# A change to a kernel

A Trainium2 kernel in raw Bass. Each change is traced through the code before it is run; then its result is given, and at the end why.

## The inputs

From the reference program:

~~~python
D_MODEL = 1024
BATCH = 1
SEQ = 512
DEPTH = 2
N_MIXERS = 2
N_A_LAYERS = (DEPTH + 1) // 2
N_B_LAYERS = DEPTH // 2
RMS_EPS = 1e-6
LRU_WIDTH = D_MODEL
LRU_HEADS = 4
LRU_BLOCK = LRU_WIDTH // LRU_HEADS
CONV_WIDTH = 4
LRU_C = 8.0
RWKV_HEAD = 64
RWKV_HEADS = D_MODEL // RWKV_HEAD
DECAY_LORA = 64
AAA_LORA = 64
GATE_LORA = 128
RWKV_GN_EPS = 64e-5
MEM_LEN = 256
MEM_HEADS = 4
MEM_HEAD_DIM = D_MODEL // MEM_HEADS
D_FF = 4 * D_MODEL
DEPTH_2 = 1
N_MEM = 256
EPS = 1e-6
HEAD_DIM = 64
DIL_PATTERNS = ((128, 1), (512, 4), (2048, 16))
N_GROUPS = len(DIL_PATTERNS)
ATTN_SLOTS = 4
ATTN_HEADS = N_GROUPS * ATTN_SLOTS
ATTN_WIDTH = ATTN_HEADS * HEAD_DIM
ATTN_OUT = ATTN_SLOTS * HEAD_DIM
ROT_DIM = HEAD_DIM // 4
ROPE_THETA = 500000.0
CONV_WIDTH_2 = 768
CONV_K = 3
MEM_HEAD_DIM_2 = 128
MEM_WIDTH = MEM_HEADS * MEM_HEAD_DIM_2
N_BRANCH = 3
IN_COLS = sum(IN_SIZES)
IN_SPLITS = tuple(int(c) for c in np.cumsum(IN_SIZES)[:-1])
N_EXPERT_GROUPS = 4
EXPERTS_PER_GROUP = 8
def setup_inputs(seed=0):
    out = dict(first_inputs(seed))
    for name, value in second_inputs(seed + 1).items():
        if name != "x":
            out[name + "_2"] = value
    return out
def setup_inputs(seed=0):
    import zlib
    import numpy as np
    out = dict(_drawn_inputs(seed))
    spreads = {}
    factors = {'a_gate_b': 7.372,
     'b_w1': 8.0,
     'b_w2': 8.0,
     'b_gn_b': 8.0,
     'g_mem_2': 8.0,
     'g_qn_attn_2': 8.0,
     'g_kn_attn_2': 8.0,
     'g_qn_mem_2': 8.0,
     'g_kn_mem_2': 8.0,
     'b_router_group_2': 33.897,
     'b_router_expert_2': 42.78,
     'g_ffn_2': 5.077}
    for name, (base, spread) in spreads.items():
        noise = np.random.default_rng([zlib.crc32(name.encode()), seed]).standard_normal(out[name].shape)
        drawn = base * np.exp(spread * noise) if base else spread * noise
        out[name] = __import__('jax').numpy.asarray(drawn.astype(out[name].dtype))
    for name, factor in factors.items():
        out[name] = (out[name] * factor).astype(out[name].dtype)
    return out
~~~

## The kernel

This version passes the check below. Parts that the changes do not touch are left out, as marked.

~~~python
from contextlib import ExitStack
import numpy as np
import concourse.bass as bass
from concourse import mybir
F32 = mybir.dt.float32
I32 = mybir.dt.int32
F32R = mybir.dt.float32r
U32 = mybir.dt.uint32
ALU = mybir.AluOpType
ACT = mybir.ActivationFunctionType
AX_X = mybir.AxisListType.X
P = 128
D = 1024
T = 512
DT = D // P
TT = T // P
M = 256
MT = M // P
FF = 4096
EPS = 1e-6
# ... lines 21 to 23 left out
HD = 64
# ... lines 25 to 39 left out
    cols, at = {}, 0
# ... lines 41 to 67 left out
        region, at, n = CCOL[name]
# ... lines 69 to 78 left out
    rot = np.zeros((P, P))
# ... lines 80 to 103 left out
    def __init__(self, name, src, cols, k=D, kind="chan", evac="act", w=None, rows=TT,
                 after=None, split=False):
        self.split = split
        self.name, self.src, self.cols, self.kind, self.evac = name, src, cols, kind, evac
        self.kp = min(k, P)
        self.kt = k // self.kp
# ... lines 110 to 112 left out
        self.after = after
        self.chunks, self.tiles = [], 0
        for c0 in range(0, cols, w):
# ... lines 116 to 123 left out
SHARED = {
# ... lines 125 to 135 left out
    "rwkv_chunk_by_vector": ["u_ready", "state_summed", "state_ready", "wkv_added"],
    "rwkv_chunk_products": ["u_part_done", "state_part_done", "wkv_done"],
# ... lines 138 to 147 stand in the diff
                          "token_done"],
    "routing_by_scalar": ["gained_ready", "row_root_ready", "group_exp_ready", "margin_exp_ready"],
# ... lines 150 to 159 left out
def program(nc, a, out, phases, known):
    ctx = ExitStack()
    with ctx:
        sems, given, marked = {}, {}, {}
        def sem(name):
            name = GROUP.get(name, name)
            if name not in sems:
                sems[name] = ctx.enter_context(nc.semaphore(name))
                given[name] = 0
            return sems[name]
        def mark(name, key, by=1):
            s = sem(name)
            given[GROUP.get(name, name)] += by
            assert (name, key) not in marked, (name, key)
            marked[name, key] = given[GROUP.get(name, name)]
            return s, by
        def at(name, key):
            if known is None:
                return sem(name), 1
            v = known[name, key]
            return at(*v) if isinstance(v, tuple) else (sem(name), v)
        def sb(name, shape, dt=F32):
            return ctx.enter_context(nc.sbuf_tensor(name, shape, dt))
# ... lines 183 to 188 left out
        X = sb("X", [P, DT, T])
        H, HP = both("H", [P, DT, T + 4])
        Wr, WP = both("Wr", [P, 4, SLOT])
        A, AP = both("A", [P, 7 * 8, T], 7)
# ... lines 193 to 199 left out
        SC, SCP = both("SC", [P, 6, T])
        SQ = SC[:, 0:2, :]
        TMP = SC[:, 2:4, :]
        RS = SC[:, 4, :]
# ... lines 204 to 207 left out
        small = sb("small", [P, 256])
# ... lines 209 to 217 left out
        S2 = ctx.enter_context(nc.psum_tensor("score_banks", [P, 2, T], F32))
        B6 = ctx.enter_context(nc.psum_tensor("turn_bank", [P, T], F32))
        B7 = ctx.enter_context(nc.psum_tensor("stat_bank", [P, T], F32))
        flat = Wr.rearrange("p r n -> p (r n)")
        def tile(n, k=None):
            return A[:, n, :] if k is None else A[:, n:n + k, :]
        def pc(name, j=0, n=1):
            first, _ = PCOL[name]
            return par[:, first + j:first + j + n]
        def cc(name, a0=0, n=None):
            r, first, m = CCOL[name]
            return con[r][:, first + a0:first + a0 + (m if n is None else n)]
        EPSC = {EPS: 0, 1e-24: 1, GN_EPS: 2, 1.0: 3, 0.0: 4}
        def eps_col(v):
            return eps_sb[:, EPSC[v]:EPSC[v] + 1]
        def hn(k):
            return H[:, k, 4:]
        def high(n):
            return AP[n // 8][:, n % 8, :]
# ... lines 237 to 242 left out
        ident, ones = cc("ident"), cc("ones")
        plan = []
        def lin(*args, **kw):
            plan.append(Lin(*args, **kw))
        def memory_plan(i, tag, after=None):
# ... lines 248 to 280 left out
            mlp_plan(1, "m1")
        if "C" in phases:
# ... lines 283 to 291 stand in the diff
                lin(n, wi[:, c:c + 768], 768, split=True)
            for b in range(3):
# ... lines 294 to 298 left out
        by_name, tile0, chunk0, tiles, nchunk = {}, {}, {}, [], 0
        for L in plan:
# ... lines 301 to 308 left out
        for tag in ("a0", "a1_"):
            if tag + "q" in by_name:
# ... lines 311 to 316 stand in the diff
                return a.a_gate_w[0, c[0]].rearrange("h (kt p) j -> p (h kt) j", p=P)
            return L.dram(*c)
        def last_use(L, n):
# ... lines 320 to 323 left out
            kg, c0, ww = L.chunks[n]
            t = -(-(c0 + ww) // P) - 1
            return (L.name, t) if kg == L.kt // L.kc - 1 else (L.name, t, kg)
        NU_, SIDE = 4 * TT, 3
        split_uses, split_from, run_of, split0, chunk_uses, run = [], [], [], {}, [], 0
        for L in plan:
            run += bool(L.chunks) and not L.split
            split0[L.name] = len(split_uses)
            for n in range(len(L.chunks)):
# ... lines 333 to 335 left out
                kg, c0, ww = L.chunks[n]
                for j in range(ww // P):
                    t = c0 // P + j
                    split_uses.append((L.name, t) if kg == L.kt // L.kc - 1 else (L.name, t, kg))
                    split_from.append((chunk0[L.name] + n, ww, j))
                    run_of.append(run)
# ... lines 342 to 348 stand in the diff
            slot_before.append(last_in.get(i))
            last_in[i] = s
        for name, free in (("w_o", ("rb_kept", (TT - 1, 7))), ("cx", ("masked", (NU_ - 1, 1)))):
            if name in split0:
                first = next(s for s in range(split0[name], len(split_uses)) if parts_slot[s] == 2)
                region_free[first] = free
        def weight_parts(s):
            if parts_slot[s] == 2:
                v = third_parts.rearrange("p a (k n) -> p a k n", k=8)
            else:
                v = WP[:, 2 + parts_slot[s], :].rearrange("p (a k n) -> p a k n", a=2, k=8)
            return v[:, 0], v[:, 1]
# ... lines 361 to 380 left out
        def first_highs(act, name, n=2):
            weights_high(act, split0[name] + n - 1)
# ... lines 383 to 393 left out
        def high_part(act, key, dst, src, ready, **kw):
            for r in ready:
                act.wait_ge(*at(*r))
            nc.scalar.activation(dst, src, ACT.Copy, **kw).then_inc(*mark("high_part_ready", key))
        def low_part(dve, key, dst, src, hi):
            dve.wait_ge(*at("high_part_ready", key))
            nc.vector.tensor_tensor(dst, src, hi, ALU.subtract).then_inc(
                *mark("low_part_ready", key))
# ... lines 402 to 414 left out
        def bank_for(pe, name, j):
            g = turn_of[name, j]
            if g >= 4:
                who, key = tiles[g - 4]
                pe.wait_ge(*at("products_read_by_" + who, key))
            return banks[g % 4]
# ... lines 421 to 426 left out
        def product(pe, name, rhs, ready, width=T, then=lambda t: None, **kw):
# ... lines 428 to 431 left out
            for n, (kg, c0, ww) in enumerate(L.chunks):
                w = slot_of(pe, name, n, L.kc, ww)
                for j in range(-(-ww // P)):
                    t, m = c0 // P + j, min(P, ww - j * P)
                    bank = bank_for(pe, name, t) if kg == 0 else psum_of(name, t)
                    for k in range(L.kc):
# ... lines 438 to 440 left out
                        mm = pe.matmul(bank[0:m, 0:width], w[:, k, j * P:j * P + m], rhs(kk),
                                       start=(kk == 0), stop=(kk == L.kt - 1))
                    mm.then_inc(
# ... lines 444 to 451 stand in the diff
                    then(t)
# ... lines 453 to 459 stand in the diff
                    pe.wait_ge(*at("weights_split", s))
                    bank = bank_for(pe, L.name, t) if kg == 0 else psum_of(L.name, t)
                    for k in range(L.kc):
# ... lines 463 to 465 left out
                        x_hi, x_lo = rhs(kk)
# ... lines 467 to 470 left out
                    mm.then_inc(*mark("products_done",
                                      (L.name, t) if kg == last_kg else (L.name, t, kg)))
# ... lines 473 to 478 stand in the diff
            banks_, weights = [], [weight_parts(s + t) for t in range(SIDE)]
            for k in range(L.kt):
                x_hi, x_lo = rhs(k)
                for t in range(SIDE):
                    if k == 0:
                        pe.wait_ge(*at("weights_split", s + t))
                        banks_.append(bank_for(pe, L.name, t))
                    pe.wait_ge(*at("high_part_ready", (n, k)))
                    hi, lo = weights[t]
# ... lines 488 to 491 left out
                pe.wait_ge(*at("low_part_ready", (n, k)))
# ... lines 493 to 501 left out
        def take_product(act, name, t, ahead=True):
# ... lines 503 to 513 left out
        def product_rows(pe, name, lhs, ready, then=lambda t: None):
# ... lines 515 to 529 left out
        def norm_squares(act, n, src, ready, tiles_=DT, width=T, dim=D, eps=EPS):
# ... lines 531 to 533 left out
        def norm_square(act, n, t, src, ready, width=T):
# ... lines 535 to 546 left out
        def norm_sum(pe, n, first=0, last=DT - 1, width=T):
# ... lines 548 to 556 left out
            act.wait_ge(*at("squares_summed", (n, tiles_ - 1)))
# ... lines 558 to 561 left out
        def norm_rstd(dve, n, width=T):
            dve.wait_ge(*at("root_ready", n))
            nc.vector.reciprocal(RS[:, 0:width], RS[:, 0:width]).then_inc(*mark("rstd_ready", n))
            dve.wait_ge(*at("rstd_ready", n))
        def norm_apply(dve, n, src, dst, gain, tiles_=DT, width=T):
            norm_rstd(dve, n, width)
            for t in range(tiles_):
                nc.vector.scalar_tensor_tensor(out=dst(t), in0=src(t), scalar=gain(t),
                                               in1=RS[:, 0:width], op0=ALU.mult, op1=ALU.mult).then_inc(
                    *mark("normed_ready", (n, t)))
            marked["norm_applied", n] = ("normed_ready", (n, tiles_ - 1))
# ... lines 573 to 621 left out
        def low_ready(n):
            return lambda k: [("low_part_ready", (n, k))]
# ... lines 624 to 643 left out
        def xt(t):
            return X[:, t, :]
        def arena(first):
            return lambda t: A[:, first + t, :]
        chain = [0]
        def link(dve, ins):
            chain[0] += 1
            ins.then_inc(sem("vector_step"), 1)
            dve.wait_ge(sem("vector_step"), chain[0])
        achain = [0]
        def alink(act, ins):
            achain[0] += 1
            ins.then_inc(sem("scalar_step"), 1)
            act.wait_ge(sem("scalar_step"), achain[0])
# ... lines 658 to 809 left out
        half = A.rearrange("p n (h t) -> p (n h) t", h=2)
        def memory(tag, k):
            return {"a0": H[:, k, 4:4 + M], "a1_": half[:, 64 + k, :], "c": half[:, 88 + k, :]}[tag]
        def key_tile(tag, j):
            return half[:, (108 if tag == "c" else 96) + j, :]
        def value_rows(tag, m, c0, n):
            first = 12 if tag == "c" else 52
            v = A[:, first:first + 4, :].rearrange("p (m a) t -> p m (a t)", m=2)
            return v[:, m, c0:c0 + n]
# ... lines 819 to 866 left out
        def probs(h):
            return A[:, 32 + 2 * (h % 2):34 + 2 * (h % 2), :].rearrange("p a (b m) -> p (a b) m", b=2)
        def turned(h, m):
            return A[:, 36 + 2 * (h % 2) + m, :]
        scores = S2.rearrange("p a (b m) -> p (a b) m", b=2)
# ... lines 872 to 881 left out
        def turned_act(act, tag, h, dt):
            for m in range(MT):
                act.wait_ge(*at("probs_turned", (tag, h, m)))
                if h >= 2 and m == 0:
                    act.wait_ge(*at("products_done", (tag + "ov", (h - 1) * dt - 1)))
                nc.scalar.activation(turned(h, m), (B6 if m == 0 else B7)[:, :], ACT.Copy).then_inc(
                    *mark("turned_ready", (tag, h, m)))
# ... lines 889 to 919 left out
        def scores_pe(pe, tag, h, dt):
            if h:
# ... lines 922 to 932 stand in the diff
        def probs_turn_pe(pe, tag, h):
            pe.wait_ge(*at("probs_normed", (tag, h)))
            pe.wait_ge(*at("products_read_by_act", (tag + "v", by_name[tag + "v"].tiles - 1)))
            for m in range(MT):
                if h:
                    pe.wait_ge(*at("turned_ready", (tag, h - 1, m)))
# ... lines 939 to 941 left out
                mm.then_inc(*mark("probs_turned", (tag, h, m)))
# ... lines 943 to 951 left out
        def softmax_max_dve(dve, tag, h, scale):
            m0 = 32 + 4 * (h % 2)
            dve.wait_ge(*at("scores_ready", (tag, h)))
            link(dve, nc.vector.tensor_reduce(small[:, m0:m0 + 4], scores, AX_X, ALU.max))
            nc.vector.tensor_scalar(small[:, m0:m0 + 4], small[:, m0:m0 + 4], -scale, None,
                                    ALU.mult).then_inc(*mark("row_max_ready", (tag, h)))
# ... lines 958 to 971 left out
        def attend_dve(dve, i, tag):
# ... lines 973 to 991 left out
            norm_add_parts(dve, tag + "x", arena(40),
                           lambda t: ("products_read_by_act", (tag + "o", t)), f"m{i}n", gain(i, 4), 48)
# ... lines 994 to 1049 stand in the diff
            return v.rearrange("p (r i) -> p r i", r=4)
# ... lines 1051 to 1094 stand in the diff
        def score_banks(i):
            return (BK[:, 0:2, :], BK[:, 2:4, :], S2[:, :, :])[i % 3].rearrange("p a t -> p (a t)")
# ... lines 1097 to 1102 left out
        FILLS = ((0, 4), (4, 2))
        def slot_out(i, s):
# ... lines 1105 to 1111 stand in the diff
                pe.wait_ge(*at("products_read_by_act", ("va", 11)))
                pe.wait_ge(*at("probs_ready", ("c", 3, TT - 1)))
# ... lines 1114 to 1168 left out
        def dil_out_dve(dve, i):
# ... lines 1170 to 1172 left out
            nc.vector.tensor_copy(by_class(tile(32 + s // 2)[r, :])[:, n, :], slot_out(i, s)).then_inc(
                *mark("slot_out_read", i))
        def dil_exp_act(act, i):
            c0 = 64 + 8 * (i % 3)
            act.wait_ge(*at("dil_max_ready", i))
            nc.scalar.activation(unit_scores(i), unit_scores(i), ACT.Exp,
                                 bias=small[:, c0 + 4:c0 + 5], scale=0.125,
                                 accum_out=small[:, c0 + 5:c0 + 6]).then_inc(
                *mark("dil_exp_ready", i))
        def dil_turn_act(act, i):
            for f, (k0, nk) in enumerate(FILLS):
                act.wait_ge(*at("dil_turned", (i, f)))
                if i >= 2:
                    act.wait_ge(*at("slot_out", i - 2))
                nc.scalar.activation(unit_turned(i)[:, k0 * P:(k0 + nk) * P],
# ... lines 1188 to 1196 stand in the diff
            if "B" not in phases:
                memory_squares(act, "c")
# ... lines 1199 to 1244 stand in the diff
            for b in range(3):
                for j in range(8):
                    ps = take_product(act, f"gate{b}", j)
                    if b:
                        act.wait_ge(*at("conv2_ready", 5))
# ... lines 1250 to 1254 left out
                high_part(act, ("merged", j), high(j), tile(42 + j), [("merged", j)])
# ... lines 1256 to 1259 left out
        def second_pe(pe):
            if "B" not in phases:
                norm_sum(pe, "cm", width=M)
# ... lines 1263 to 1282 stand in the diff
                if i >= 2:
# ... lines 1284 to 1290 stand in the diff
            for b in range(3):
                product(pe, f"gate{b}", hn_parts2, lambda k: [])
# ... lines 1293 to 1296 left out
            product(pe, "wout2", parts(0, 8), low_ready("merged"),
                    then=lambda t: t and router_pe(pe, t - 1))
# ... lines 1299 to 1313 stand in the diff
                if 1 <= i <= NU:
# ... lines 1315 to 1322 stand in the diff
                    dve.wait_ge(*at("products_read_by_act", (n, j)))
                link(dve, nc.vector.tensor_tensor(u, u, tile(6 + j), ALU.mult))
# ... lines 1325 to 1333 left out
            for b in range(3):
                for j in range(8):
                    dve.wait_ge(*at("products_read_by_act", (f"gate{b}", j)))
# ... lines 1337 to 1340 left out
                    if b:
                        dve.wait_ge(*at("products_read_by_dve", (f"proj{b}", j)))
                        ins = nc.vector.tensor_tensor(tile(42 + j), tile(42 + j), dst, ALU.add)
# ... lines 1344 to 1348 left out
                                low_part(dve, ("merged", j - 1), high(7 + j), tile(41 + j),
                                         high(j - 1))
            low_part(dve, ("merged", 7), high(15), tile(49), high(7))
# ... lines 1352 to 1924 left out
        def take(act, name, dst, func, bias=None, n=8, rows=P):
            for j in range(n):
                ps = take_product(act, name, j)
                kw = {} if bias is None else {"bias": pc(bias, j)}
                nc.scalar.activation(dst(j), ps[0:rows, :], func, **kw).then_inc(
                    *mark("products_read_by_act", (name, j)))
# ... lines 1931 to 1950 left out
            def square(j):
                act.wait_ge(*at("kk_raw", j))
                if j >= 2:
                    act.wait_ge(*at("kk_summed", j - 2))
                nc.scalar.activation(SQ[:, j % 2, :], tile(48 + j), ACT.Square).then_inc(
                    *mark("kk_square", j))
# ... lines 1957 to 2043 left out
        def gmask(part, n=1):
# ... lines 2045 to 2472 left out
                pe.matmul((B6, B7)[j % 2][:, :], cc("blk"), tile(Y0 + j), start=True,
                          stop=True).then_inc(*mark("y_summed", j))
# ... lines 2475 to 2551 left out
        def _(pool):
# ... lines 2553 to 2582 left out
            if "C" in phases:
                if "B" in phases:
                    pool.wait_ge(*at("products_done", ("m1down1", 7)))
                pool.dma_start(shared[:, 0:CWIDTH["C"]], a.conC).then_inc(
                    *mark("loaded_conC", 0, 16))
                if "B" not in phases:
                    pool.dma_start(half[:, 88:96, :], a.mem2T).then_inc(*mark("loaded_c", 0, 16))
                pos = a.positions_2.broadcast_to([P, T])
                pool.dma_start(tile(20).bitcast(I32), pos).then_inc(
# ... lines 2592 to 2596 left out
                pool.dma_start(BR[:, 0:4], a.b_router_group_2.broadcast_to([P, 4])).then_inc(
# ... lines 2598 to 2604 stand in the diff
                pool.wait_ge(*at("products_done", split_uses[third_uses[-1]]))
# ... lines 2606 to 2611 left out
        def _(act):
# ... lines 2613 to 2719 left out
    _, counts = build(None)
    nc, _ = build(counts)
# ... lines 2722 to 2726 left out
~~~

## The check

Each version is built for the chip and then run in the instruction-level simulator with its race detector on. The run must end, and the outputs must be finite and agree with the reference within bounds. A version can fail by a data race, a semaphore race, a deadlock, NaN or inf, wrong values, a read of memory that it has not written, or a refusal by the build. The simulator fills memory that was never written with NaN and refuses most reads of bytes that still belong to an earlier tile.

## Change 1, to the kernel above

~~~diff
--- before.py
+++ after.py
@@ -138,10 +138,11 @@
     "dilated_by_vector": ["masked", "dil_max_ready", "dil_normed", "slot_out_read"],
     "dilated_by_scalar": ["dil_exp_ready", "dil_turned_read"],
     "dilated_products": ["dil_scores_done", "dil_turned", "slot_out"],
-    "heads_by_vector": ["head_normed", "residual_free", "angle_ready", "rotated_read", "roped",
-                        "conv2_ready", "merged"],
-    "heads_by_scalar": ["head_square", "head_root", "half_sine_ready", "sine_ready"],
-    "heads_products": ["head_summed", "rotated"],
+    "heads_by_vector": ["key_normed", "residual_free", "angle_ready", "query_scale_ready",
+                        "head_scale_ready", "rotated_read", "roped", "conv2_ready", "merged"],
+    "heads_by_scalar": ["key_square", "key_root", "head_square", "head_root", "half_sine_ready",
+                        "sine_ready"],
+    "heads_products": ["key_summed", "head_summed", "rotated", "scale_spread"],
     "branches_by_act": ["branch_scaled", "projected"],
     "routing_by_vector": ["row_scale_ready", "group_shifted", "margin_ready", "choices_ready",
                           "extras_known", "rows_known", "first_places_ready", "hidden_ready",
@@ -283,9 +284,9 @@
             wi = a.w_in_2[0]
             lin("ck", a.w_mem_kv_2[0][:, 0:512], 512)
             lin("cv", a.w_mem_kv_2[0][:, 512:1024], 512, kind="row", rows=MT, w=256)
-            lin("cq", wi[:, 4608:5120], 512)
-            lin("qa", wi[:, 0:768], 768)
-            lin("ka", wi[:, 768:1536], 768)
+            lin("cq", wi[:, 4608:5120], 512, split=True)
+            lin("qa", wi[:, 0:768], 768, split=True)
+            lin("ka", wi[:, 768:1536], 768, split=True)
             lin("cov", None, 512, kind="attn", w=512)
             lin("va", wi[:, 1536:2304], 768, kind="row", rows=TT, w=256)
             for n, c in (("cx", 2304), ("cc", 3840), ("cb", 3072)):
@@ -311,6 +312,11 @@
                 q0 = tile0[tag + "q"]
                 late, first = tiles[q0 + 7], tiles[q0 + 8:q0 + 10]
                 tiles[q0 + 7:q0 + 10] = first + [late]
+        if "cov" in by_name:
+            moved = tiles[tile0["cov"]:tile0["cov"] + 4]
+            del tiles[tile0["cov"]:tile0["cov"] + 4]
+            for h in range(4):
+                tiles.insert(tile0["qa"] + 2 * h + 5 + h, moved[h])
         turn_of = {key: g for g, (_, key) in enumerate(tiles)}
         def chunk_source(L, c):
             if L.kind == "gates":
@@ -342,7 +348,8 @@
                 chunk_uses.append(("weights_split", len(split_uses) - 1))
         parts_slot, slot_before, region_free, last_in = [], [], {}, {}
         for s in range(len(split_uses)):
-            two = split_uses[s][0] in ("r", "k_", "v_")
+            two = split_uses[s][0] in ("r", "k_", "v_", "cq", "qa", "ka") or \
+                split_uses[s] in (("cx", 0), ("cx", 1))
             order_ = [i for i in range(2 if two else 3)]
             i = min(order_, key=lambda i: last_in.get(i, -1))
             parts_slot.append(i)
@@ -444,8 +451,12 @@
                         *mark("products_done", (name, t) if kg == last_kg else (name, t, kg)))
                     if kg == last_kg:
                         then(t)
-        def split_product(pe, L, rhs, ready, then, early=None):
+        def split_product(pe, L, rhs, ready, then, early=None, pair=False):
             s, last_kg = split0[L.name], L.kt // L.kc - 1
+            if pair:
+                two_together(pe, L, rhs, ready)
+                for t in range(2):
+                    then(t)
             if early:
                 side_by_side(pe, L, rhs, *early)
                 for t in range(SIDE):
@@ -453,7 +464,7 @@
             for kg, c0, ww in L.chunks:
                 for j in range(ww // P):
                     t = c0 // P + j
-                    if early and t < SIDE:
+                    if early and t < SIDE or pair and t < 2:
                         s += 1
                         continue
                     hi, lo = weight_parts(s)
@@ -473,6 +484,23 @@
                     if kg == last_kg:
                         then(t)
                     s += 1
+        def two_together(pe, L, rhs, ready):
+            s, banks_ = split0[L.name], []
+            for k in range(L.kt):
+                for r in ready(k):
+                    pe.wait_ge(*at(*r))
+                x_hi, x_lo = rhs(k)
+                for t in range(2):
+                    if k == 0:
+                        pe.wait_ge(*at("weights_split", s + t))
+                        banks_.append(bank_for(pe, L.name, t))
+                    hi, lo = weight_parts(s + t)
+                    pe.matmul(banks_[t][:, :], hi[:, k, :], x_hi, start=(k == 0), stop=False)
+                    pe.matmul(banks_[t][:, :], hi[:, k, :], x_lo, start=False, stop=False)
+                    mm = pe.matmul(banks_[t][:, :], lo[:, k, :], x_hi, start=False,
+                                   stop=(k == L.kt - 1))
+                    if k == L.kt - 1:
+                        mm.then_inc(*mark("products_done", (L.name, t)))
         def side_by_side(pe, L, rhs, n, square):
             s, k_last = split0[L.name], L.kt - 1
             assert L.kt == L.kc
@@ -922,11 +950,11 @@
                 pe.wait_ge(*at("probs_ready", (tag, h - 1, TT - 1)))
             own = tag == "c"
             pe.wait_ge(
-                *at(*(("head_normed", 3) if own else ("products_read_by_act", (tag + "k", 7)))))
+                *at(*(("key_normed", 3) if own else ("products_read_by_act", (tag + "k", 7)))))
             for q in range(TT):
                 for d in range(dt):
                     pe.wait_ge(
-                        *at(*(("head_normed", 4 + h) if own else ("products_read_by_dve", (tag + "q", h * dt + d)))))
+                        *at(*(("products_read_by_act", ("cq", h)) if own else ("products_read_by_dve", (tag + "q", h * dt + d)))))
                     mm = pe.matmul(scores[:, q, :], tile(16 + h * dt + d)[:, q * P:(q + 1) * P],
                                    key_tile(tag, h * dt + d), start=(d == 0), stop=(d == dt - 1))
             mm.then_inc(*mark("scores_ready", (tag, h)))
@@ -994,56 +1022,151 @@
         ROPE_C1, ROPE_C2 = 6.28125, 0.0019350051879882812
         ROPE_C3 = 2 * np.pi - ROPE_C1 - ROPE_C2
         MAGIC = 12582912.0
-        HNORM = [(half[:, 108 + j, :], M, "ones", P, pc("knm")) for j in range(4)] + \
-                [(tile(16 + j), T, "ones", P, pc("qnm")) for j in range(4)] + \
-                [(tile(j), T, "blk", HD, pc("qn")) for j in range(6)] + \
-                [(tile(6 + j), T, "blk", HD, pc("kn")) for j in range(6)]
-        HREADY = [("ck", j) for j in range(4)] + [("cq", j) for j in range(4)] + \
-                 [("qa", j) for j in range(6)] + [("ka", j) for j in range(6)]
-        def hnorm_act(act, lo, hi, between):
-            def square(i):
-                src, w = HNORM[i][0], HNORM[i][1]
-                act.wait_ge(*at("products_read_by_act", HREADY[i]))
-                if i >= lo + 2:
-                    act.wait_ge(*at("head_summed", i - 2))
-                elif lo == 0:
-                    act.wait_ge(*at("squares_summed", ("cn", 7)))
-                nc.scalar.activation(SQ[:, i % 2, 0:w], src, ACT.Square).then_inc(
-                    *mark("head_square", i))
-            square(lo)
-            for i in range(lo, hi):
-                if i + 1 < hi:
-                    square(i + 1)
-                between(i - lo)
-                act.wait_ge(*at("head_summed", i))
-                w = HNORM[i][1]
-                if i >= lo + 2:
-                    act.wait_ge(*at("head_normed", i - 2))
-                elif lo == 0:
-                    act.wait_ge(*at("residual_free", 0))
-                nc.scalar.activation(TMP[:, i % 2, 0:w], (B6, B7)[i % 2][:, 0:w], ACT.Sqrt,
-                                     scale=1.0 / HNORM[i][3], bias=eps_col(EPS)).then_inc(
-                    *mark("head_root", i))
-        def hnorm_pe(pe, lo, first, last):
-            for i in range(lo + first, lo + last + 1):
-                pe.wait_ge(*at("head_square", i))
-                if i >= lo + 2:
-                    pe.wait_ge(*at("head_root", i - 2))
-                elif lo == 0:
-                    pe.wait_ge(*at("root_ready", "cn"))
-                else:
-                    pe.wait_ge(*at("turned_ready", ("c", 3, MT - 1)))
-                w = HNORM[i][1]
-                pe.matmul((B6, B7)[i % 2][:, 0:w], cc(HNORM[i][2]), SQ[:, i % 2, 0:w],
-                          start=True, stop=True).then_inc(*mark("head_summed", i))
-        def hnorm_dve(dve, lo, hi):
-            for i in range(lo, hi):
-                src, w, _, _, g = HNORM[i]
-                dve.wait_ge(*at("head_root", i))
-                s = TMP[:, i % 2, 0:w]
-                link(dve, nc.vector.reciprocal(s, s))
-                nc.vector.scalar_tensor_tensor(out=src, in0=src, scalar=g, in1=s, op0=ALU.mult,
-                                               op1=ALU.mult).then_inc(*mark("head_normed", i))
+        PLAIN = [tile(n) for n in (21, 22, 23, 40, 41, 42, 43, 48)]
+        LOW2 = [high(n) for n in (28, 29, 30, 31, 50, 51, 52, 53)]
+        HSQ = [tile(46), tile(47)]
+        SINE, COSINE = tile(44), tile(45)
+        QSCALE = small[:, 96:112]
+        QSCALE_NEG = small[:, 112:128]
+        def hn_parts2(k):
+            return HP[:, k, 4:], LOW2[k]
+        def head_columns(i):
+            return (4 * i, 1) if i < 4 else (16 + 8 * (i - 4), 2)
+        def key_square_at(j):
+            return SQ[:, j // 2, (j % 2) * M:(j % 2 + 1) * M]
+        def key_squares_act(act):
+            act.wait_ge(*at("squares_summed", ("cn", 7)))
+            for j in range(4):
+                nc.scalar.activation(key_square_at(j), key_tile("c", j), ACT.Square).then_inc(
+                    *mark("key_square", j))
+        def key_sum_pe(pe, j):
+            pe.wait_ge(*at("key_square", j))
+            if j:
+                pe.wait_ge(*at("key_root", j - 1))
+            pe.matmul(B6[:, 0:M], ones, key_square_at(j), start=True, stop=True).then_inc(
+                *mark("key_summed", j))
+        def key_root_act(act, j):
+            act.wait_ge(*at("key_summed", j))
+            if j >= 2:
+                act.wait_ge(*at("key_normed", j - 2))
+            else:
+                act.wait_ge(*at("residual_free", 0))
+            nc.scalar.activation(TMP[:, j % 2, 0:M], B6[:, 0:M], ACT.Sqrt, scale=1.0 / P,
+                                 bias=eps_col(EPS)).then_inc(*mark("key_root", j))
+        def key_norm_dve(dve, j):
+            dve.wait_ge(*at("key_root", j))
+            r = TMP[:, j % 2, 0:M]
+            link(dve, nc.vector.reciprocal(r, r))
+            nc.vector.scalar_tensor_tensor(out=key_tile("c", j), in0=key_tile("c", j),
+                                           scalar=pc("knm"), in1=r, op0=ALU.mult,
+                                           op1=ALU.mult).then_inc(*mark("key_normed", j))
+        def take_head(act, i, name, j, dst, gain_, order_):
+            ps = take_product(act, name, j)
+            if i >= 2:
+                act.wait_ge(*at("head_summed", i - 2))
+            nc.scalar.activation(order_[0](HSQ[i % 2]), order_[1](ps), ACT.Square).then_inc(
+                *mark("head_square", i))
+            nc.scalar.activation(order_[0](dst), order_[1](ps), ACT.Copy, scale=gain_).then_inc(
+                *mark("products_read_by_act", (name, j)))
+        def head_sums_pe(pe, i):
+            pe.wait_ge(*at("head_square", i))
+            if i == 0:
+                pe.wait_ge(*at("root_ready", "cn"))
+            if i in (4, 10):
+                pe.wait_ge(*at("head_root", i // 6))
+            c0, n = head_columns(i)
+            for m in range(TT):
+                mm = pe.matmul(B7[:, c0 + n * m:c0 + n * m + n], HSQ[i % 2][:, m * P:(m + 1) * P],
+                               ones[:, 0:1] if n == 1 else cc("blk")[:, 0:P:HD],
+                               start=True, stop=True)
+            mm.then_inc(*mark("head_summed", i))
+        def head_scale(part):
+            return QSCALE if part == 0 else small[:, 80 + 48 * part:128 + 48 * part]
+        def head_root_act(act, part):
+            act.wait_ge(*at("head_summed", 3 + 6 * part))
+            n = 16 if part == 0 else 48
+            c0 = 0 if part == 0 else 48 * part - 32
+            nc.scalar.activation(head_scale(part), B7[:, c0:c0 + n], ACT.Sqrt,
+                                 scale=1.0 / (P if part == 0 else HD),
+                                 bias=eps_col(EPS)).then_inc(*mark("head_root", part))
+        def head_scale_dve(dve, part):
+            dve.wait_ge(*at("head_root", part))
+            r = head_scale(part)
+            if part:
+                nc.vector.reciprocal(r, r).then_inc(*mark("head_scale_ready", part))
+                return
+            link(dve, nc.vector.reciprocal(r, r))
+            link(dve, nc.vector.tensor_scalar(r, r, P ** -0.5, None, ALU.mult))
+            nc.vector.tensor_scalar(QSCALE_NEG, r, -1.0, None, ALU.mult).then_inc(
+                *mark("query_scale_ready", 0))
+        def query_scale(h, q):
+            return small[:, 96 + 4 * h + q:97 + 4 * h + q]
+        def own_max_dve(dve, h):
+            m0 = 32 + 4 * (h % 2)
+            dve.wait_ge(*at("scores_ready", ("c", h)))
+            link(dve, nc.vector.tensor_reduce(small[:, m0:m0 + 4], scores, AX_X, ALU.max))
+            nc.vector.tensor_tensor(small[:, m0:m0 + 4], small[:, m0:m0 + 4],
+                                    QSCALE_NEG[:, 4 * h:4 * h + 4], ALU.mult).then_inc(
+                *mark("row_max_ready", ("c", h)))
+        def own_exp_act(act, h):
+            act.wait_ge(*at("row_max_ready", ("c", h)))
+            if h >= 2:
+                act.wait_ge(*at("probs_turned", ("c", h - 2, 1)))
+            for q in range(TT):
+                nc.scalar.activation(probs(h)[:, q, :], scores[:, q, :], ACT.Exp,
+                                     bias=small[:, 32 + 4 * (h % 2) + q:33 + 4 * (h % 2) + q],
+                                     scale=query_scale(h, q),
+                                     accum_out=small[:, 40 + 4 * (h % 2) + q:41 + 4 * (h % 2) + q]).then_inc(
+                    *mark("probs_ready", ("c", h, q)))
+        def own_turn_pe(pe, h, m):
+            pe.wait_ge(*at("probs_normed", ("c", h)))
+            if h or m:
+                pe.wait_ge(*at("turned_ready", ("c", h - 1 + m, 1 - m)))
+            for q in range(TT):
+                mm = pe.transpose(B6[:, q * P:(q + 1) * P], probs(h)[:, q, m * P:(m + 1) * P], ident)
+            mm.then_inc(*mark("probs_turned", ("c", h, m)))
+        def own_turned_act(act, h, m):
+            act.wait_ge(*at("probs_turned", ("c", h, m)))
+            if h >= 2 and m == 0:
+                act.wait_ge(*at("products_done", ("cov", h - 2)))
+            nc.scalar.activation(turned(h, m), B6[:, :], ACT.Copy).then_inc(
+                *mark("turned_ready", ("c", h, m)))
+        def own_mix_pe(pe, h):
+            bank = bank_for(pe, "cov", h)
+            for m in range(MT):
+                pe.wait_ge(*at("turned_ready", ("c", h, m)))
+                mm = pe.matmul(bank[:, :], value_rows("c", m, h * P, P), turned(h, m),
+                               start=(m == 0), stop=(m == MT - 1))
+            mm.then_inc(*mark("products_done", ("cov", h)))
+        def own_step_pe(pe, n):
+            if n == 0:
+                head_sums_pe(pe, 2)
+                head_sums_pe(pe, 3)
+            elif n <= 11:
+                head_sums_pe(pe, 3 + n)
+            if n % 2 == 0:
+                if 2 <= n <= 8:
+                    own_turn_pe(pe, n // 2 - 1, 0)
+                if 4 <= n <= 10:
+                    own_mix_pe(pe, n // 2 - 2)
+                if n <= 6:
+                    scores_pe(pe, "c", n // 2, 1)
+            elif 3 <= n <= 9:
+                own_turn_pe(pe, n // 2 - 1, 1)
+        def own_step_act(act, n):
+            if n == 0:
+                head_root_act(act, 0)
+            if n == 7:
+                head_root_act(act, 1)
+            if n % 2 == 0:
+                if n <= 6:
+                    own_exp_act(act, n // 2)
+                if 2 <= n <= 8:
+                    own_turned_act(act, n // 2 - 1, 0)
+                if 4 <= n <= 10:
+                    mixed_act(act, "c", n // 2 - 2, 1)
+            elif 3 <= n <= 9:
+                own_turned_act(act, n // 2 - 1, 1)
         def by_class(v):
             return v.rearrange("p (i r) -> p r i", r=4)
         def class_order(v):
@@ -1051,44 +1174,61 @@
         def angles_dve(dve):
             dve.wait_ge(*at("loaded_conC", 0))
             dve.wait_ge(*at("loaded_positions", 0))
-            dve.wait_ge(*at("head_normed", 7))
-            ang, k = TMP[:, 0, :], TMP[:, 1, :]
-            link(dve, nc.vector.tensor_copy(class_order(ang),
-                                            by_class(tile(20).bitcast(I32))))
+            dve.wait_ge(*at("products_done", ("cv", 3)))
+            ang, k = SINE, COSINE
+            link(dve, nc.vector.tensor_copy(class_order(ang), by_class(tile(20).bitcast(I32))))
             link(dve, nc.vector.tensor_scalar(ang, ang, cc("inv"), None, ALU.mult))
             link(dve, nc.vector.tensor_scalar(k, ang, 1.0 / (2 * np.pi), MAGIC, ALU.mult, ALU.add))
             link(dve, nc.vector.tensor_scalar(k, k, -MAGIC, None, ALU.add))
             for c in (ROPE_C1, ROPE_C2, ROPE_C3):
                 link(dve, nc.vector.scalar_tensor_tensor(out=ang, in0=k, scalar=-c, in1=ang,
                                                          op0=ALU.mult, op1=ALU.add))
-            nc.vector.tensor_scalar(tile(19), ang, 3.1415925, -3.1415925, ALU.min, ALU.max).then_inc(
+            nc.vector.tensor_scalar(ang, ang, 3.1415925, -3.1415925, ALU.min, ALU.max).then_inc(
                 *mark("angle_ready", 0))
+        def cosines_dve(dve):
             dve.wait_ge(*at("half_sine_ready", 0))
-            link(dve, nc.vector.tensor_tensor(tile(18), tile(18), tile(18), ALU.mult))
-            link(dve, nc.vector.tensor_scalar(tile(18), tile(18), -2.0, 1.0, ALU.mult, ALU.add))
+            link(dve, nc.vector.tensor_tensor(COSINE, COSINE, COSINE, ALU.mult))
+            link(dve, nc.vector.tensor_scalar(COSINE, COSINE, -2.0, 1.0, ALU.mult, ALU.add))
         def angles_act(act):
             act.wait_ge(*at("angle_ready", 0))
-            nc.scalar.activation(tile(18), tile(19), ACT.Sin, scale=0.5).then_inc(
+            nc.scalar.activation(COSINE, SINE, ACT.Sin, scale=0.5).then_inc(
                 *mark("half_sine_ready", 0))
-            nc.scalar.activation(tile(19), tile(19), ACT.Sin).then_inc(*mark("sine_ready", 0))
-        def rope_pe(pe):
-            for i in range(12):
-                pe.wait_ge(*at("head_normed", 8 + i))
-                pe.wait_ge(*at("head_root", 19))
-                if i >= 2:
-                    pe.wait_ge(*at("rotated_read", i - 2))
-                pe.matmul((B6, B7)[i % 2][:, :], cc("rot"), tile(i), start=True, stop=True).then_inc(
-                    *mark("rotated", i))
-        def rope_dve(dve):
-            dve.wait_ge(*at("sine_ready", 0))
-            dve.wait_ge(*at("head_normed", 19))
-            for i in range(12):
-                dve.wait_ge(*at("rotated", i))
-                nc.vector.tensor_tensor(TMP[:, i % 2, :], (B6, B7)[i % 2][:, :], tile(19),
-                                        ALU.mult).then_inc(*mark("rotated_read", i))
-                link(dve, nc.vector.tensor_tensor(tile(i), tile(i), tile(18), ALU.mult))
-                nc.vector.tensor_tensor(tile(i), tile(i), TMP[:, i % 2, :], ALU.add).then_inc(
-                    *mark("roped", i))
+            alink(act, nc.scalar.activation(SINE, SINE, ACT.Sin))
+            marked["sine_ready", 0] = ("half_sine_ready", 0)
+        ROPE = (0, 2, 4, 6, 8, 10, 1, 3, 5, 7, 9, 11)
+        def rope_pe(pe, n):
+            i = ROPE[n]
+            name, j = ("qa", i) if i < 6 else ("ka", i - 6)
+            pe.wait_ge(*at("products_read_by_act", (name, j)))
+            if n >= 2:
+                pe.wait_ge(*at("rotated_read", n - 2))
+            elif n == 1:
+                pe.wait_ge(*at("head_root", 2))
+            else:
+                pe.wait_ge(*at("turned_ready", ("c", 3, 1)))
+            pe.matmul((B6, B7)[n % 2][:, :], cc("rot"), tile(i), start=True, stop=True).then_inc(
+                *mark("rotated", n))
+            pe.wait_ge(*at("head_scale_ready", 1 + (i >= 6)))
+            if n >= 2:
+                pe.wait_ge(*at("roped", n - 2))
+            else:
+                pe.wait_ge(*at("probs_ready", ("c", 3, TT - 1)))
+            for m in range(TT):
+                for e in range(2):
+                    c = 128 + 8 * i + 2 * m + e
+                    mm = pe.matmul(S2[HD * e:HD * e + HD, n % 2, m * P:(m + 1) * P],
+                                   small[:, c:c + 1].broadcast_to([P, HD]), ident,
+                                   start=True, stop=True)
+            mm.then_inc(*mark("scale_spread", n))
+        def rope_dve(dve, n):
+            t, w = tile(ROPE[n]), TMP[:, n % 2, :]
+            dve.wait_ge(*at("rotated", n))
+            nc.vector.tensor_tensor(w, (B6, B7)[n % 2][:, :], SINE, ALU.mult).then_inc(
+                *mark("rotated_read", n))
+            link(dve, nc.vector.tensor_tensor(t, t, COSINE, ALU.mult))
+            link(dve, nc.vector.tensor_tensor(t, t, w, ALU.add))
+            dve.wait_ge(*at("scale_spread", n))
+            nc.vector.tensor_tensor(t, t, S2[:, n % 2, :], ALU.mult).then_inc(*mark("roped", n))
         UNITS = [(s, n) for s in range(4) for n in range(TT)]
         VA = A[:, 12:18, :].rearrange("p a t -> p (a t)").rearrange("p (m c) -> p m c", m=TT)
         SCORES = 6 * P
@@ -1105,7 +1245,7 @@
             return score_banks(i)[64 * (s % 2):64 * (s % 2) + 64, SCORES:SCORES + P]
         def dil_scores_pe(pe, i):
             s, n = UNITS[i]
-            pe.wait_ge(*at("roped", 11))
+            pe.wait_ge(*at("roped", 5 if i < 2 else 11))
             if i >= 3:
                 pe.wait_ge(*at("masked", (i - 3, 1)))
             else:
@@ -1188,9 +1328,6 @@
                                      (B6, B7)[f][:, 0:nk * P], ACT.Copy).then_inc(
                     *mark("dil_turned_read", (i, f)))
         NU = len(UNITS)
-        LOW2 = [high(n) for n in (28, 29, 30, 31, 50, 51, 52, 53)]
-        def hn_parts2(k):
-            return HP[:, k, 4:], LOW2[k]
         def gate_tile(b, j):
             return tile((34, 0, 8)[b] + j)
         def second_act(act, prev):
@@ -1199,46 +1336,36 @@
             for j in range(4):
                 take_key(act, "c", j)
             norm_squares(act, "cn", xt, x_ready(prev))
+            key_squares_act(act)
             for j in range(4):
                 take_value(act, "c", j)
-            take(act, "cq", arena(16), ACT.Copy, n=4)
-            def take_qa(j):
-                if j < 6:
-                    ps = take_product(act, "qa", j)
-                    nc.scalar.activation(class_order(tile(j)), by_class(ps), ACT.Copy).then_inc(
-                        *mark("products_read_by_act", ("qa", j)))
-            hnorm_act(act, 0, 8, take_qa)
-            for j in range(6):
-                ps = take_product(act, "ka", j)
-                nc.scalar.activation(class_order(tile(6 + j)), by_class(ps), ACT.Copy).then_inc(
-                    *mark("products_read_by_act", ("ka", j)))
-            for h in range(4):
-                softmax_act(act, "c", h, P ** -0.5)
-                if h:
-                    turned_act(act, "c", h - 1, 1)
-                    mixed_act(act, "c", h - 1, 1)
-            turned_act(act, "c", 3, 1)
-            mixed_act(act, "c", 3, 1)
-            def take_va(j):
+            key_root_act(act, 0)
+            first_highs(act, "cq", 2)
+            for k in range(DT):
+                high_part(act, ("normed", k), HP[:, k, 4:], PLAIN[k], [("normed_ready", ("cn", k))])
+            as_is, turned_ = (lambda v: v, lambda v: v), (class_order, by_class)
+            for j in range(4):
+                take_head(act, j, "cq", j, tile(16 + j), pc("qnm"), as_is)
+                if j:
+                    key_root_act(act, j)
+                if j == 2:
+                    angles_act(act)
+            for n in range(12):
+                take_head(act, 4 + n, "qa" if n < 6 else "ka", n % 6, tile(n),
+                          pc("qn" if n < 6 else "kn"), turned_)
+                own_step_act(act, n)
+            head_root_act(act, 2)
+            for j in range(12):
                 ps = take_product(act, "va", j)
                 nc.scalar.activation(VA[:, j % TT, (j // TT) * 256:(j // TT + 1) * 256],
                                      ps[:, 0:256], ACT.Copy).then_inc(
                     *mark("products_read_by_act", ("va", j)))
-            angles_act(act)
-            hnorm_act(act, 8, 20, take_va)
             first_highs(act, "cx", 2)
             for i in range(NU + 2):
                 if i >= 2:
                     dil_turn_act(act, i - 2)
                 if i < NU:
                     dil_exp_act(act, i)
-                if i < DT:
-                    high_part(act, ("normed", i), SCP[:, i % 2, :], hn(i),
-                              [("normed_in_parts", i - 2)] if i >= 2 else [])
-                if 1 <= i <= DT:
-                    act.wait_ge(*at("low_part_ready", ("normed", i - 1)))
-                    nc.scalar.activation(HP[:, i - 1, 4:], SCP[:, (i - 1) % 2, :], ACT.Copy).then_inc(
-                        *mark("normed_in_parts", i - 1))
             act.wait_ge(*at("slot_out", NU - 1))
             for n, first in (("cx", 0), ("cc", 6), ("cb", 12)):
                 take(act, n, arena(first), ACT.Copy, n=6)
@@ -1263,20 +1390,23 @@
             keys_pe(pe, "c")
             norm_sum(pe, "cn")
             values_pe(pe, "c")
-            product(pe, "cq", hn, lambda k: [("normed_ready", ("cn", k))])
+            def between(t):
+                if t != 1:
+                    key_sum_pe(pe, max(t, 1))
+                if t == 2:
+                    head_sums_pe(pe, 0)
+                    head_sums_pe(pe, 1)
+            key_sum_pe(pe, 0)
+            product(pe, "cq", hn_parts2, low_ready("normed"), then=between, pair=True)
+            product(pe, "qa", hn_parts2, lambda k: [], then=lambda t: own_step_pe(pe, t))
+            product(pe, "ka", hn_parts2, lambda k: [], then=lambda t: own_step_pe(pe, 6 + t))
             pe.wait_ge(*at("loaded_conC", 0))
-            product(pe, "qa", hn, lambda k: [], then=lambda t: hnorm_pe(pe, 0, t, t))
-            hnorm_pe(pe, 0, 6, 7)
-            product(pe, "ka", hn, lambda k: [])
-            for h in range(5):
-                if h < 4:
-                    scores_pe(pe, "c", h, 1)
-                if h:
-                    probs_turn_pe(pe, "c", h - 1)
-                    mix_pe(pe, "c", h - 1, 1)
-            product_rows(pe, "va", lambda k, m: by_class(hn(k))[:, m, :], lambda k: [],
-                         then=lambda t: hnorm_pe(pe, 8, t, t))
-            rope_pe(pe)
+            def with_rope(t):
+                if t == 0:
+                    head_sums_pe(pe, 15)
+                rope_pe(pe, t)
+            product_rows(pe, "va", lambda k, m: by_class(PLAIN[k])[:, m, :], lambda k: [],
+                         then=with_rope)
             for i in range(NU + 2):
                 if i < NU:
                     dil_scores_pe(pe, i)
@@ -1284,7 +1414,7 @@
                     dil_mix_pe(pe, i - 2)
             pe.wait_ge(*at("slot_out_read", NU - 1))
             for n in ("cx", "cc", "cb"):
-                product(pe, n, hn_parts2, lambda k: [("normed_in_parts", k)])
+                product(pe, n, hn_parts2, lambda k: [])
             branch = (arena(32), arena(18), arena(24))
             ready = (lambda k: [("slot_out_read", NU - 1)], lambda k: [("conv2_ready", k)],
                      lambda k: [("products_read_by_act", ("cov", k))])
@@ -1299,15 +1429,30 @@
         def second_dve(dve):
             if "B" not in phases:
                 memory_norm(dve, "c")
-            norm_apply(dve, "cn", xt, hn, lambda t: pc("g_mix", t))
             nc.vector.memset(small[:, 254:255], 0.0).then_inc(*mark("residual_free", 0))
-            hnorm_dve(dve, 0, 8)
+            norm_rstd(dve, "cn")
+            for k in range(DT + 1):
+                if k < DT:
+                    nc.vector.scalar_tensor_tensor(
+                        out=PLAIN[k], in0=xt(k), scalar=pc("g_mix", k), in1=RS[:, :], op0=ALU.mult,
+                        op1=ALU.mult).then_inc(*mark("normed_ready", ("cn", k)))
+                if k:
+                    low_part(dve, ("normed", k - 1), LOW2[k - 1], PLAIN[k - 1], HP[:, k - 1, 4:])
+            marked["norm_applied", "cn"] = ("normed_ready", ("cn", DT - 1))
+            for j in range(2):
+                key_norm_dve(dve, j)
+            angles_dve(dve)
+            for j in range(2, 4):
+                key_norm_dve(dve, j)
+            cosines_dve(dve)
+            head_scale_dve(dve, 0)
             for h in range(4):
-                softmax_max_dve(dve, "c", h, P ** -0.5)
+                own_max_dve(dve, h)
                 softmax_norm_dve(dve, "c", h)
-            angles_dve(dve)
-            hnorm_dve(dve, 8, 20)
-            rope_dve(dve)
+            head_scale_dve(dve, 1)
+            head_scale_dve(dve, 2)
+            for n in range(12):
+                rope_dve(dve, n)
             for i in range(NU + 3):
                 if i >= 3:
                     dil_out_dve(dve, i - 3)
@@ -1315,8 +1460,6 @@
                     dil_norm_dve(dve, i - 1)
                 if i < NU:
                     dil_mask_dve(dve, i)
-                if i < DT:
-                    low_part(dve, ("normed", i), LOW2[i], hn(i), SCP[:, i % 2, :])
             for j in range(6):
                 u, y = tile(j), tile(18 + j)
                 for n in ("cx", "cc", "cb"):
@@ -2598,7 +2741,7 @@
                     *mark("loaded_router_bias", 0, 16))
                 pool.dma_start(BR[:, 4:36], a.b_router_expert_2.broadcast_to([P, 32])).then_inc(
                     *mark("loaded_router_bias2", 0, 16))
-                for n in ("cx", "cc", "cb", "gate0", "gate1", "gate2", "wout2"):
+                for n in ("cq", "qa", "ka", "cx", "cc", "cb", "gate0", "gate1", "gate2", "wout2"):
                     split_weights(pool, n)
             if "D" in phases:
                 third_uses = [s for s in range(len(split_uses)) if parts_slot[s] == 2]
~~~

### Trace

1. Diff inventory.
- Semaphore groups: `head_normed` goes. `key_*`, `query_scale_ready`, `head_scale_ready` and `scale_spread` come.
- `cq`, `qa` and `ka` become split linears. The four `cov` turns move in `tiles`. These linears and `cx` tiles 0 and 1 use two parts slots.
- `two_together` runs two banks at once.
- Key norms use SQ, TMP and B6. Head sums use tiles 46 and 47 and B7 columns 0 to 111. Scales live in `small[:, 96:224]`.
- Attention uses B6 and S2, woven into qa/ka. Sine and cosine are tiles 44 and 45.
- Rope uses B6/B7 and S2. `dil_scores_pe` waits for roped 5 or 11.
- The normed input moves to PLAIN, with high parts in HP and low parts in LOW2. Pool also splits cq, qa and ka.

2. Does `tiles` match PE order? The inserts land at qa0+5, +8, +11 and +14. The order becomes qa0..qa4, cov0, qa5, ka0, cov1, ka1, ka2, cov2, ka3, ka4, cov3, ka5. On PE, `own_mix_pe` runs at n = 4, 6, 8 and 10, after qa4, ka0, ka2 and ka4. These agree. For ka1 (index 9), g-4 is cov0, which ACT reads at n=4. For ka3 it is cov1, read at n=6. Both reads precede on ACT without needing the waiting product.

3. Are overlaid tiles free? `memory("c")` is half 88..95, tiles 44 to 47. `angles_dve` waits for `("cv", 3)` before writing 44 and 45. HSQ is written after `take_product` of cq, and cq follows cv on PE, whose matmuls complete in order. PLAIN uses 21..23, 40..43 and 48. It misses values 12..15, queries 16..19, positions 20, probs and turned 32..39, and keys 54..55. VA overwrites 12..17 only after `mixed_act` of head 3, hence after the scores and mixes. The `cov` destination is unprinted, though the branch read implies tiles 24 and up.

4. Key norm start. `key_squares_act` waits for squares_summed 7, which depends on a later ACT square than the key writes, so the keys are complete and SQ is free. PE writes B6 for key j+1 only after `key_root` j. TMP[j%2] is reused after `key_normed` j-2. `residual_free` precedes `norm_rstd` on DVE, so it cannot block.

5. Can the cq stage deadlock? After the pair, PE does key_sum 1 (needs root 0, issued before the high parts), then tile 2. Its weights follow ACT's take of an earlier tile. ACT does heads 0 and 1 and root 1. PE `between(2)` does key_sum 2 and head sums 0 and 1. ACT head 2 waits for head_summed 0, present. Root 2 waits for key_normed 0. `angles_act` needs DVE, which has passed keys 0 and 1. Head 3 and root 3 then pair with key_sum 3. No cycle.

6. The `loaded_conC` wait moved behind ka, yet `head_sums_pe(4)` reads `cc("blk")` at n=1. Could that race? It waits for `head_square` 4. ACT issues that after `angles_act`, which waited for `angle_ready`, and DVE had waited for `loaded_conC`. The chain orders the load even if blk lies in that region.

7. B7 sharing. Query columns are 0..15, qa 16..63, ka 64..111. ACT root 0 reads after sum 3, and PE sum 4 waits for root 0 (4//6). At n=7, PE sum 10 waits for root 1. ACT issues root 1 after taking ka1, whose product precedes sum 10, so no cycle. Sum 15 follows va tile 0. Rope n=1, the first full B7 write, waits for `head_root` 2. Each sum is a single start/stop matmul, so clearing bits harms nothing: the Trainium skill's PSUM page says data stay.

8. Attention steps. At n=2, PE does turn(0,0) after probs_normed 0, then scores 1. ACT does exp 1 and turned(0,0). At n=3, turn(0,1) waits for turned(0,0). At n=4, mix 0 needs turned(0,0) and (0,1), both issued by ACT by n=3. At n=10 only mix 3 remains, with turned(3,1) from n=9. The first turn of B6 is ordered after `key_root` 3 through key_normed 3 and the probabilities. Values are covered, since turned_ready is later on ACT than the value copies. `own_exp_act` for h=2 waits for probs_turned(0,1), from n=3.

9. Values of the scale. A query sum puts position on the partition and m in the column, so `4*h+q` matches. The root uses 1/128, then reciprocal and P**-0.5. The scale is positive, so the row max times the negative scale is the right bias. Gain is applied after the square on ACT. `ACT.Copy` with a [P,1] scale is a new operand form in the printed lines. The ScalarE page allows a pointer scale for ACTIVATE, though the builder's own limits are not shown.

10. Rope. `scale_spread` takes column 128+8i+2m+e. The head_scale parts are `small[:,128:176]` and `[176:224]`, and i=11 ends at 223. With identity moving, the output row is the scale per position. HSQ was stored in class order, as were the tiles, so positions match. Outputs at partitions 0 and 64 lie in different quadrants. The stationary view has step 0; TensorE start partitions remain legal. Rotation commutes with the per-position scale.

11. Rope hazards. B6/B7 reuse waits for `rotated_read` n-2, S2 reuse for `roped` n-2, and the first S2 use for probs_ready of head 3. DVE rewrites `tile(ROPE[n])` after `rotated` n. The later linked multiply finishes after the w write, and its semaphore wait stands before the addition. SINE is finished by `alink` before later ACT marks that PE waits for. n=3 needs head_scale_ready 2, reachable after root 2.

12. `roped` 5 for units 0 and 1: tiles 0, 2, 4, 6, 8 and 10 are done, matching slot 0's three groups. Their scores use BK, not S2, and va 11 has been read. Turns in B6/B7 need dil_normed 0, which DVE issues after all rope steps. Unit 2 uses S2 and waits for roped 11.

13. Parts slots. `cx` 0 and 1 stay in two slots, so `first_highs` does not need the region freed by the last mask; the third slot starts at cx 2. `weights_high`, `take_product`'s look-ahead and the raw ring are left out, so how ka hands slots to va and cx cannot be followed. The scheme matches the r/k_/v_ treatment and the run counter.

14. HP and LOW2 stay live until gate2. H's old readers precede X's completion, and PLAIN's last reader is va, before the tiles 18..23 and 42 and up are rewritten. Removed `normed_in_parts` waits have no printed reader left.

15. Weighing: every printed edge closes. The riskiest new access is blk at head sum 4, closed by the `angle_ready` chain; next come the operand form in step 9 and the unseen ring. The forecast is a pass.

Verdict before the run: it passes the check (chance of passing: 73 in 100).

### Result

The version passed the check. It also gave the right result on a Trainium2 chip.

## Why change 1 passed

A near version deadlocked:

~~~text
DeadlockException: Deadlock detected!
simulate(): machine quiescent with 30 timeline(s) still parked — deadlock:
  core 0 I-1124: parked on SemWait { wait: SyncWait { sync_type: semaphore, id: 135, ant_name: Some("weights_high"), wait_mode: sem_ge_imm, wait_value: Some(233), wait_reg: None }, receive_overhead_ns: 35 }
  core 0 I-18104: parked on SemWait { wait: SyncWait { sync_type: semaphore, id: 194, ant_name: Some("dilated_by_vector"), wait_mode: sem_ge_imm, wait_value: Some(4), wait_reg: None }, receive_overhead_ns: 12 }
[cut]
~~~

From that version to this one:

~~~diff
--- before.py
+++ after.py
@@ -349,5 +349,6 @@
         parts_slot, slot_before, region_free, last_in = [], [], {}, {}
         for s in range(len(split_uses)):
-            two = split_uses[s][0] in ("r", "k_", "v_", "cq", "qa", "ka")
+            two = split_uses[s][0] in ("r", "k_", "v_", "cq", "qa", "ka") or \
+                split_uses[s] in (("cx", 0), ("cx", 1))
             order_ = [i for i in range(2 if two else 3)]
             i = min(order_, key=lambda i: last_in.get(i, -1))
~~~

The easiest place to break is the slot given to the first `cx` weights. `i = min(order_, key=lambda i: last_in.get(i, -1))` takes the slot whose last use is oldest. `cq`, `qa` and `ka` are confined to two slots, so slot 2 is the oldest when `cx` begins. The code's rule then ties the first slot-2 use from `cx` onward to `("masked", (NU_ - 1, 1))`, the last mask of the dilated attention.

`first_highs(act, "cx", 2)` stands before the loop that issues `dil_exp_act`. With `("cx", 0)` in slot 2, ACT would need that weight before the loop, while the last mask needs the loop to run. That is a cycle. The added `split_uses[s] in (("cx", 0), ("cx", 1))` keeps both in slots 0 and 1, so slot 2 is first used at `cx` 2, past what `first_highs` asks for.

The near version lacks only this term and deadlocked, parked on `weights_high` at 233 and on `dilated_by_vector` at 4. The first is likely a consumer of the high parts that ACT never made. The second is an early value of the dilated stage, likely PE waiting for the first `dil_normed`, not the last mask itself. The body of `weights_high` and the wait on `region_free` are left out. The rule comes from the code; the message confirms the hang.

The trace in hindsight. The forecast was right. Step 13 decided it: it says `first_highs` "does not need the region freed by the last mask; the third slot starts at cx 2", which is the property whose loss deadlocked the near version. Step 15 nevertheless names `blk` at head sum 4 as the riskiest access and ranks this place only as "the unseen ring".

The turn order, the B7 columns 0 to 111 and the last scale column 223 all recount correctly.

Step 13 rested on left-out lines for `weights_high` and the ring, and step 12 for the wait on `dil_normed`. The result settles the open doubts of steps 9 and 13: the `ACT.Copy` with a per-partition scale was accepted, and the hand-over of slots ran, in the simulator and with the right result on the chip.

To carry over. When more linears join a least-recently-used ring of weight slots, recompute which slot the next linear's first tiles receive. Check that no tile prepared before a loop lands in a region that only the end of that loop frees.
